# A change to a kernel

A Trainium2 kernel in raw Bass. Each change is traced through the code before it is run; then its result is given, and at the end why.

## The inputs

From the reference program:

~~~python
D_MODEL = 1024
BATCH = 1
SEQ = 512
DEPTH = 1
N_HEADS = 16
HEAD_DIM = D_MODEL // N_HEADS
N_MIXERS = 2
CHUNK = 64
LEFT_CHUNKS = 8
BAND = (LEFT_CHUNKS + 1) * CHUNK
REL_CLIP = 128
N_REL = (CHUNK - 1) + REL_CLIP + 1
Q_BLOCK = 128
D_FF = int(math.ceil(D_MODEL * 8 / 3 / 256) * 256)
N_A_LAYERS = (DEPTH + N_MIXERS - 1) // N_MIXERS
RMS_EPS = 1e-6
N_BRANCH = 4
BRANCH_WIDTH = 512
EPS = 1e-6
GM_GROUPS = 4
GM_CHUNK = 128
GM_GROUP_DIM = BRANCH_WIDTH // GM_GROUPS
DSA_HEADS = 4
DSA_HEAD_DIM = BRANCH_WIDTH // DSA_HEADS
DSA_LATENT = 128
IDX_HEADS = 4
IDX_DIM = 64
TOPK_MAX = 256
CONV_WIDTH = 3
FOX_HEADS = 4
FOX_HEAD_DIM = BRANCH_WIDTH // FOX_HEADS
W = BRANCH_WIDTH
IN_SPLITS = (
    W, W, W,
    W, DSA_LATENT, IDX_HEADS * IDX_DIM, IDX_DIM, IDX_HEADS, W,
    W, W, W, W,
    W, W, W, FOX_HEADS, W,
    N_BRANCH * D_MODEL,
)
IN_WIDTH = sum(IN_SPLITS)
_drawn_inputs = setup_inputs
def setup_inputs(seed=0):
    out = dict(first_inputs(seed))
    for name, value in second_inputs(seed + 1).items():
        if name != "x":
            out[name + "_2"] = value
    return out
def setup_inputs(seed=0):
    import zlib
    import numpy as np
    out = dict(_drawn_inputs(seed))
    spreads = {}
    factors = {'g_post_mix': 3.314,
     'g_pre_ffn': 3.199,
     'g_post_ffn': 4.819,
     'norm_g_2': 4.023,
     'gm_ln_g_2': 28.183,
     'gm_ln_b_2': 64.0,
     'gm_b_s_2': 6.193,
     'dsa_kv_g_2': 22.882,
     'dsa_w_uk_2': 4.159,
     'fox_b_f_2': 50.424}
    for name, (base, spread) in spreads.items():
        noise = np.random.default_rng([zlib.crc32(name.encode()), seed]).standard_normal(out[name].shape)
        drawn = base * np.exp(spread * noise) if base else spread * noise
        out[name] = __import__('jax').numpy.asarray(drawn.astype(out[name].dtype))
    for name, factor in factors.items():
        out[name] = (out[name] * factor).astype(out[name].dtype)
    return out
~~~

## The kernel

This version passes the check below. Parts that the changes do not touch are left out, as marked.

~~~python
from contextlib import ExitStack
import numpy as np
import concourse.bass as bass
from concourse import mybir
F32 = mybir.dt.float32
F32R = mybir.dt.float32r
ACT = mybir.ActivationFunctionType
ALU = mybir.AluOpType
AX_X = mybir.AxisListType.X
P = 128
S = 512
TT = S // P
D = 1024
KD = D // P
# ... lines 15 to 21 stand in the diff
QUADS = 2
QK2 = GU[0] // 2
ST = S // 2
W = 512
KW = W // P
# ... lines 27 to 31 left out
NEG = -1e30
# ... lines 33 to 35 left out
RING = 2
PARTS = 4
# ... lines 38 to 49 left out
QK_HEADS = P // HD
WHOLE, SUM_1, SUM_2, PLAIN_22, SUM_3, PLAIN_21, SUM_4 = range(7)
# ... lines 52 to 58 stand in the diff
    def add(name, blocks, uses):
        nonlocal n, e, open_blocks
# ... lines 61 to 108 left out
FIRST, USE, DONE = plan()
N_OPERANDS = len(DONE)
def places():
    slot, loads, at, ordinary, count = {}, {}, {}, 0, [0] * 4
# ... lines 113 to 116 left out
        loads[b] = count[where]
# ... lines 118 to 133 left out
    split_at, last = {}, {}
    for b in range(N_OPERANDS):
        split_at[b] = RING if b == FIRST["a_v"][0] else (b - (b > FIRST["a_v"][0])) % RING
        last[b] = max((o for o in range(b) if split_at[o] == split_at[b]), default=None)
    return slot, loads, at, split_at, last
SLOT, LOADS, STREAM_AT, SPLIT_AT, BEFORE = places()
N_BLOCKS = len(STREAM_AT)
UNITS = [("mha", h, t) for h in range(HEADS) for t in range(TT)]
UNITS += [("fox", h, t) for h in range(BH) for t in range(TT)]
UNITS += [("dsa", h, t) for h in range(BH) for t in range(TT)]
U_FOX = HEADS * TT
U_DSA = U_FOX + BH * TT
# ... lines 146 to 162 left out
def build(nc, dram, out):
    ctx = ExitStack()
    with ctx:
        def sb(name, shape, dt=F32):
            return ctx.enter_context(nc.sbuf_tensor(name, shape, dt))
        def sem(name):
            return ctx.enter_context(nc.semaphore(name))
# ... lines 170 to 172 left out
        xT_hi = sb("xT_hi", [P, KD, S], F32R)
        xT_lo = sb("xT_lo", [P, KD, S], F32R)
# ... lines 175 to 192 left out
        negmax = sb("negmax", [P, 4])
        psums = sb("psums", [P, 4])
# ... lines 195 to 202 left out
        def view(at, *shape):
            n = int(np.prod(shape))
            v = arena[:, at:at + n]
            if len(shape) == 2:
                v = v.rearrange("p (a b) -> p a b", b=shape[1])
            if len(shape) == 3:
                v = v.rearrange("p (a b c) -> p a b c", b=shape[1], c=shape[2])
            return v
        SOFT = 9992
# ... lines 212 to 222 stand in the diff
        xn = view(4096, 2, D)
        junk = view(6144, D)
        sg = view(7168, 2, S)
# ... lines 226 to 272 left out
        pair = (slice(0, HD), slice(HD, P))
        mT_hi, mT_lo = act_hi[:, KW:3 * KW, :], act_lo[:, KW:3 * KW, :]
        bank = [ctx.enter_context(nc.psum_tensor(f"bank{i}", [P, S], F32)) for i in range(4)]
        sc = [ctx.enter_context(nc.psum_tensor(f"sc{i}", [P, S], F32)) for i in range(2)]
        tp = ctx.enter_context(nc.psum_tensor("tp", [P, S], F32))
        ob = ctx.enter_context(nc.psum_tensor("ob", [P, S], F32))
# ... lines 279 to 283 left out
        w_half = [sem(f"w_half{i}") for i in range(RING)]
        first_gain = sem("first_gain")
        w_rounded, w_split, w_used = sem("w_rounded"), sem("w_split"), sem("w_used")
        bank_full = sem("bank_full")
        bank_free = [sem(f"bank_free{i}") for i in range(4)]
        x_tile = [sem(f"x_tile{t}") for t in range(TT)]
        gains_loaded, gpost_loaded, const_loaded = sem("gains_loaded"), sem("gpost_loaded"), sem("const_loaded")
        x2_spilled, x2_loaded, aconst_loaded, out_stored = sem("x2_spilled"), sem("x2_loaded"), sem("aconst_loaded"), sem("out_stored")
# ... lines 292 to 305 stand in the diff
        o_free, o_rounded = sem("o_free"), sem("o_rounded")
        olat_ready, ydsa_ready = sem("olat_ready"), sem("ydsa_ready")
# ... lines 308 to 324 left out
        def freed(e):
            return bank_free[e % 4], e // 4 + 1
# ... lines 327 to 336 left out
        def step(steps, n):
            for _ in range(n):
                next(steps, None)
        def step_between(steps, n, *others):
            for _ in range(n):
                next(steps, None)
                for other in others:
                    next(other, None)
# ... lines 345 to 359 left out
        O_FOX = HEADS // 2
# ... lines 361 to 363 left out
        def _(sp):
            def load(b):
                where = SLOT[b]
                if b >= RING:
                    before = max(o for o in range(b) if SLOT[o] == where)
                    for f in range(QUADS):
                        if before == FIRST[f"quad{f}"] + PLAIN_22:
                            sp.wait_ge(w_summed, 4 * f + 3)
                    sp.wait_ge(w_split, PARTS * (before + 1))
                sp.dma_start(w_raw[where], stream[STREAM_AT[b], :, :]).then_inc(w_loaded[where], 16)
            def loads(b, end):
                for o in range(b, end):
                    load(o)
# ... lines 377 to 395 left out
            sp.dma_start(g_first[:, :], dram["g_first"].partition_broadcast(P)).then_inc(first_gain, 16)
# ... lines 397 to 399 left out
            sp.dma_start(x_sb[:, 3, :], x_tok[:, 3, :]).then_inc(x_tile[3], 16)
            sp.dma_start(g_post[:, :], dram["g_post_mix"].partition_broadcast(P)).then_inc(gpost_loaded, 16)
# ... lines 402 to 408 stand in the diff
                loads(FIRST[f"gu{f}"], FIRST[f"quad{f}"])
                load_quad(f)
            loads(FIRST["gu2"], FIRST["gu2"] + 2)
            sp.wait_ge(lhs_split, len(LHS) * QK2 * QUADS)
            sp.dma_start(g_post[:, :], dram["g_post_ffn"].partition_broadcast(P)).then_inc(gpost_loaded, 16)
            sp.dma_start(g_first[:, :], dram["norm_g"].partition_broadcast(P)).then_inc(gains_loaded, 16)
# ... lines 415 to 418 left out
            sp.dma_start(g_post[:, 0:W], dram["ln_g"].partition_broadcast(P)).then_inc(gpost_loaded, 16)
            sp.dma_start(g_post[:, W:2 * W], dram["ln_b"].partition_broadcast(P)).then_inc(gpost_loaded, 16)
# ... lines 421 to 446 left out
        def _(pool):
# ... lines 448 to 456 left out
            def reciprocal_roots(*names):
                for n, (name, _) in enumerate(NORMS):
# ... lines 459 to 473 stand in the diff
            nc.gpsimd.memset(tri, 1.0).then_inc(tri_made, 1)
            pool.wait_ge(tri_made, 1)
# ... lines 476 to 488 left out
        def _(act):
            def split_parts(b):
                if b >= N_OPERANDS:
                    return
                if b >= RING:
                    if b in LOADS:
                        act.wait_ge(w_loaded[SLOT[b]], 16 * LOADS[b])
                    for f in range(QUADS):
                        if b - FIRST[f"quad{f}"] in (SUM_1, SUM_2, SUM_3, SUM_4):
                            act.wait_ge(w_summed, 4 * f + 1 + (SUM_1, SUM_2, SUM_3, SUM_4).index(b - FIRST[f"quad{f}"]))
                    if BEFORE[b] is not None:
                        block_done(act, BEFORE[b])
                    else:
                        act.wait_ge(folded, 8 * (QUADS + 1))
                for i in range(PARTS):
                    if b < RING and i in (0, PARTS // 2):
                        act.wait_ge(w_loaded[b] if i else w_half[b], 16)
                    cols = part_columns(i)
                    nc.scalar.activation(w_hi[SPLIT_AT[b]][:, cols], w_raw[SLOT[b]][:, cols], ACT.Copy).then_inc(w_rounded, 1)
                    yield
            def split(b):
                step(split_parts(b), PARTS)
            def read_out(dst, e, func=ACT.Copy):
                act.wait_ge(bank_full, e + 1)
                nc.scalar.activation(dst, bank[e % 4][:, :], func).then_inc(bank_free[e % 4], 1)
# ... lines 514 to 525 left out
            def norms(r, squares_b, early, late=None):
# ... lines 527 to 559 left out
                    squares_x(3)
# ... lines 561 to 606 stand in the diff
            parts = split_parts(0)
# ... lines 608 to 624 left out
            for h in range(2):
                b = FIRST[f"v{h}"]
# ... lines 627 to 670 stand in the diff
            split(FIRST["wo0"] + 3)
            def squares_wo1(t):
                act.wait_ge(bank_full, USE["wo1"] + t + 1)
                sum_squares("post1b", t, bank[(USE["wo1"] + t) % 4][:, :])
            norms(1, squares_wo1, FIRST["wo1"] + 2, FIRST["wo1"] + 3)
            def round_lhs(f, p, *names):
                for name in names:
                    if name in sums:
                        act.wait_ge(x_summed, 4 * (QK2 * f + p) + 1 + ("s3", "s1", "s2", "s4").index(name))
                    nc.scalar.activation(lhs_hi[name][:, p, :], lhs_raw[name], ACT.Copy).then_inc(lhs_rounded, 1)
# ... lines 681 to 918 left out
        def _(dve):
            def split_parts(b):
                if b >= N_OPERANDS:
                    return
                for i in range(PARTS):
                    dve.wait_ge(w_rounded, PARTS * b + i + 1)
                    cols = part_columns(i)
                    nc.vector.tensor_tensor(w_lo[SPLIT_AT[b]][:, cols], w_raw[SLOT[b]][:, cols], w_hi[SPLIT_AT[b]][:, cols].bitcast(F32),
                                            ALU.subtract).then_inc(w_split, 1)
                    yield
            def split(b):
                step(split_parts(b), PARTS)
# ... lines 931 to 969 left out
            def norms(r, src, add_b, gain_b, early, late=None):
# ... lines 971 to 1002 left out
                else:
# ... lines 1004 to 1030 left out
                    split_xT(pre, 2)
                    scale(3)
# ... lines 1033 to 1040 stand in the diff
                        s = s_ring[:, i % 4, 0:nk]
                        if kind == "fox":
# ... lines 1043 to 1070 stand in the diff
                        dve.wait_ge(p_ready, u + 1)
                        nc.vector.reciprocal(rinv[:, u % 4:u % 4 + 1], psums[:, u % 4:u % 4 + 1]).then_inc(rinv_ready, 1)
                        dve.wait_ge(rinv_ready, u + 1)
                        nc.vector.tensor_scalar(s_ring[:, u % 4, 0:nk], s_ring[:, u % 4, 0:nk], rinv[:, u % 4:u % 4 + 1], None,
                                                ALU.mult).then_inc(pn_ready, 1)
                    if o_done_early and lo <= i - 5 < hi:
                        o_done_early(i - 5)
                    yield
# ... lines 1079 to 1100 left out
            def pair_out(u):
                if u % (2 * TT) == 2 * TT - 1:
                    hp = u // (2 * TT)
# ... lines 1104 to 1136 stand in the diff
                dve.wait_ge(sumsq_done, SCOL["post1" + "ab"[h], t] + 1)
# ... lines 1138 to 1145 stand in the diff
            split(FIRST["wo0"] + 3)
            norms(1, m_sb, lambda t: None, lambda t: gain_wo(1, t), FIRST["wo1"] + 2, FIRST["wo1"] + 3)
            def add_down(h, t):
                e = USE[f"down{h}"] + t
                dve.wait_ge(folded, 8 + 16)
                dve.wait_ge(bank_full, e + 1)
                part = m_sb[:, t, W * h:W * h + W]
                nc.vector.tensor_tensor(part, part, bank[e % 4][:, :], ALU.add).then_inc(bank_free[e % 4], 1)
            def gain_down(h, t):
                dve.wait_ge(gpost_loaded, 32)
                dve.wait_ge(*freed(USE[f"down{h}"] + t))
# ... lines 1157 to 1526 left out
        def _(pe):
# ... lines 1528 to 1537 left out
            def feature_chunk(b, e, c, kc, rhs_hi, rhs_lo, tok=slice(0, S), full=True, steps=None, at=(), arriving=False):
                for k in range(kc):
# ... lines 1540 to 1544 left out
                    if full and k == kc - 1:
                        last.then_inc(bank_full, 1)
                    if k in at:
                        step(steps, 1)
            def feature_major(b, e, chunks, kc, rhs_hi, rhs_lo, steps=None, at=((),) * 4):
                for c in range(chunks):
                    open_bank(e + c)
                    feature_chunk(b, e + c, c, kc, rhs_hi, rhs_lo, steps=steps, at=at[c], arriving=c == 0)
# ... lines 1553 to 1565 stand in the diff
                        w = slice(at, at + wid)
                        tok = slice(P * t, P * t + P)
                        last = product(bank[(e + t) % 4][:, 0:wid], lhs_hi[:, k0 + k, tok], lhs_lo[:, k0 + k, tok], w_hi[SPLIT_AT[b]][:, w],
                                       w_lo[SPLIT_AT[b]][:, w], k0 + k == 0, k0 + k == total - 1)
                        if k == kc - 1 and i == len(counts) - 1:
                            last.then_inc(bank_full, 1)
                        if k == kc - 1 and i < len(counts) - 1 and t == TT - 1:
                            last.then_inc(w_used, 1)
                        if after:
                            after(i, t, k)
# ... lines 1576 to 1584 left out
            def tiles_ready(name, t):
                pe.wait_ge(xT_split, 2 * (TT * pre_use[name] + t))
# ... lines 1587 to 1591 left out
            def first_products():
# ... lines 1593 to 1606 left out
                def rest_of_w(i, t):
                    for k in range(KW):
                        if t == 0:
                            pe.wait_ge(w_split, PARTS * i + k + 1)
                        tok = slice(P * t, P * t + P)
# ... lines 1612 to 1638 left out
                for i in (0, 1):
# ... lines 1640 to 1646 stand in the diff
                    if i < hi:
                        kind, h, t = UNITS[i]
                        score_parts, _ = operands(h, t)
                        if i >= 2:
                            if UNITS[i - 2][0] == "fox":
                                pe.wait_ge(sc_free, i - 2 - U_FOX + 1)
                            else:
                                pe.wait_ge(s_ready, i - 1)
                        for n, (q, k) in enumerate(score_parts):
                            last = nc.tensor.matmul(sc[i % 2][:, 0:P * (t + 1)], q, k, start=n == 0, stop=n == len(score_parts) - 1)
                        last.then_inc(sc_ready, 1)
                    if lo <= i - 3 < hi:
                        u = i - 3
                        t = UNITS[u][2]
                        pe.wait_ge(pn_ready, u + 1)
                        if u >= 1:
                            pe.wait_ge(pT_ready, u)
# ... lines 1664 to 1680 stand in the diff
            def keep_warm(n):
                for _ in range(n):
                    nc.tensor.matmul(bank[3][:, 0:P], ident[:, :], ident[:, :], start=True, stop=True)
# ... lines 1684 to 1686 left out
            transpose_tile("pre0", 1, (0,))
            first_products()
# ... lines 1689 to 1719 stand in the diff
                for t in (2, 3):
                    transpose_tile("pre1", t)
                    yield
            last_tiles = last_transposes()
            for half in range(2):
                tok = slice(S // 2 * half, S // 2 * half + S // 2)
                for i in range(2):
# ... lines 1727 to 1732 left out
                    for c in range(2):
                        if half == 0:
                            open_bank(e + c)
                        at = ((), (((6,), (4,))[c]))[i] if half == 0 else ()
                        feature_chunk(b, e + c, c, KD, xT_hi, xT_lo, tok, full=half == 1, steps=last_tiles, at=at,
                                      arriving=half == 0 and c == 0)
            def quad(f):
                b = FIRST[f"quad{f}"]
                last_uses = USE[f"gu{f + 1}"] - 4
                for i, name in enumerate(LHS):
                    o, where = b + i, QUAD_BANK[i]
                    opens = where not in QUAD_BANK[:i]
                    for r in range(2):
# ... lines 1746 to 1749 left out
                        for k in range(QK2):
                            if r == 0:
                                pe.wait_ge(w_split, PARTS * o + k + 1)
                                pe.wait_ge(lhs_split, lhs_at(f, k if name == "a11" else QK2 - 1, name))
                            tok = slice(P * r, P * r + P)
# ... lines 1755 to 1757 left out
            for f in range(QUADS + 1):
                for i in range(0 if f else 2, GU[f]):
# ... lines 1760 to 1773 stand in the diff
            def small_products():
# ... lines 1775 to 1799 left out
                for t in range(1, TT):
                    for h in range(IDX_H):
                        n = PREP_IDX + IDX_H * (t - 1) + h
                        pe.wait_ge(prep_free, n - 1)
                        tok, keys = slice(P * t, P * t + P), slice(0, P * (t + 1))
# ... lines 1805 to 1846 left out
            fox = attention(U_FOX, U_DSA, fox_operands, TT, lambda g: pe.wait_ge(o_free, O_FOX + g), lambda g: None)
# ... lines 1848 to 1856 left out
            def dsa_finish(g):
                pe.wait_ge(olat_ready, g + 1)
                nc.tensor.matmul(ob[:, :], wuv[:, g, :], olat, start=True, stop=True).then_inc(ydsa_ready, 1)
# ... lines 1860 to 1866 left out
            pe.wait_ge(prep_free, N_PREP)
# ... lines 1868 to 1874 stand in the diff
            token_major(FIRST["out1"], USE["out1"], (4, 4), W, mT_hi, mT_lo, order=[(i, t) for i in range(2) for t in range(TT - 1)])
            tok = slice(P * (TT - 1), P * TT)
            for part in range(2):
                e = USE["out1"] + TT - 1 + part
                open_bank(e)
                for k in range(KD):
                    b, at = FIRST["out1"] + k // KW, W * (k % KW) + W // 2 * part
# ... lines 1882 to 1884 left out
                last.then_inc(bank_full, 1)
def pack_rows(w, rows, cols):
    part = w[rows][:, cols].reshape(-1, P, len(cols)).transpose(1, 0, 2)
    chunks = max(part.shape[1], KD // 2)
    out = np.zeros((P, chunks, BLK // chunks), w.dtype)
    out[:, :part.shape[1], :len(cols)] = part
    return out.reshape(P, BLK)
def weight_stream(a):
    blocks = []
    r = lambda *x: np.concatenate([np.arange(*p) for p in x])
    w_qkv, w_in = a["w_qkv"][0], a["w_in_2"][0]
    every = np.arange(D)
    def token_blocks(w, rows, cols, step=4):
        for k in range(0, len(rows), step * P):
            blocks.append(pack_rows(w, rows[k:k + step * P], cols))
# ... lines 1900 to 1906 stand in the diff
    w_down, at = a["w_down"][0], 0
    for f, count in enumerate(GU):
        for i in range(at, at + count):
# ... lines 1910 to 1939 left out
    for br in ORDER:
        n = BRANCH[br]
        for half in range(2):
            for i in range(2):
                at = col["gates"][0] + D * n + W * half + 256 * i
# ... lines 1945 to 1948 left out
    assert len(blocks) == N_BLOCKS, (len(blocks), N_BLOCKS)
    return np.stack(blocks)
def kernel(**inputs):
# ... lines 1952 to 1958 stand in the diff
        "bias": a["rel_bias"][0][:, clip],
# ... lines 1960 to 1971 left out
    feeds, dram = {}, {}
    for name, v in arrays.items():
        v = np.ascontiguousarray(v)
        feeds[f"in_{name}"] = v
        dram[name] = nc.dram_tensor(f"in_{name}", v.shape, mybir.dt.from_np(v.dtype), kind="ExternalInput").ap()
# ... lines 1977 to 1980 left out
~~~

## The check

Each version is built for the chip and then run in the instruction-level simulator with its race detector on. The run must end, and the outputs must be finite and agree with the reference within bounds. A version can fail by a data race, a semaphore race, a deadlock, NaN or inf, wrong values, a read of memory that it has not written, or a refusal by the build. The simulator fills memory that was never written with NaN and refuses most reads of bytes that still belong to an earlier tile. The race detector takes semaphore waits and drains, with what follows from them, as order. Queue order serves between TensorE's matmuls and transposes, except in the row-tile case below; on another engine it does not order a compute instruction's write after an earlier compute instruction's read, whatever the distance. It also counts as data races, when nothing orders them, two engines on one PSUM bank and 32-partition quadrant, reads included; two matmuls from different row tiles of one tiling mode into one bank and quadrant; and two Pool instructions in which different Q7 cores both read or both write the same 16 partitions, the cores being counted from each operand's start partition. A wait on an engine's compute instruction covers its earlier compute instructions. Most reads of SBUF or PSUM bytes last written under another tensor's name are refused, padding included.

## Change 1, to the kernel above

~~~diff
--- before.py
+++ after.py
@@ -15,7 +15,7 @@
 HEADS, HD = 16, 64
 CHUNK = 64
 REL_CLIP = 128
-BIAS_W = 2 * P
+BIAS_W = S
 FF = 2816
 FC = FF // P
 GU = (8, 8, 6)
@@ -52,7 +52,8 @@
 LHS = ("a11", "s1", "s2", "s4", "s3", "a12", "a22")
 LHS_STEP = {"a11": 0, "s3": 1, "s1": 2, "s2": 3, "s4": 4, "a12": 5, "a22": 6}
 QUAD_BANK = (0, 2, 1, 2, 1, 0, 1)
-MHA_AT, MHA_FIRST_AT, PAIR_AT, ONE_AT = (2, 4, 6, 7), (3, 5, 7), (0, 4), (0,)
+MHA_AT, MHA_FIRST_AT, PAIR_AT, ONE_AT = (1, 3, 5, 7), (3, 5, 7), (0, 4), (0,)
+TAIL_AT = (0, 2, 3, 5, 6, 8, 10, 11, 13, 14), (0, 2, 4, 5, 7, 8)
 SMALL_AT = (((0, 1, 3, 4, 6), (0, 3, 5, 7)), ((0, 3, 6), (0, 4)), ((0, 4), (0, 4)), ((), ()))
 def plan():
     first, use, done, n, e, open_blocks = {}, {}, [], 0, 0, 0
@@ -212,11 +213,11 @@
         q_st = [act_hi[:, KD + 2 * i:KD + 2 * i + 2, :] for i in range(2)]
         k_st = [act_lo[:, KD + 2 * i:KD + 2 * i + 2, :] for i in range(2)]
         k_lo = [[part[:, KD - 2 + i, :] for part in (act_hi, act_lo)] for i in range(2)]
-        v_wide = view(0, TT, HEADS * P)
-        v_place = [v_wide[:, t, :].rearrange("p (a w) -> p a w", w=2 * P) for t in range(TT)]
-        biases = view(8192, 4, BIAS_W)
+        v = view(0, TT, HEADS * HD)
+        biases = [view(at, BIAS_W) for at in (SOFT + 4 * S, SOFT + 5 * S, SOFT + 6 * S, 9088)]
         s_ring = view(SOFT, 4, S)
         pT = view(SOFT + 4 * S, 3, S)
+        head_pT_at = [4096 + 1664 * i for i in range(3)]
         oT_hi, oT_lo = act_hi[:, 0:KD, :], act_lo[:, 0:KD, :]
         m_sb = view(0, TT, D)
         m_gained = view(9216, TT, D)
@@ -292,14 +293,14 @@
         latent_loaded = sem("latent_loaded")
         cum_stored, cum_loaded = sem("cum_stored"), sem("cum_loaded")
         qi_rounded, ki_rounded = sem("qi_rounded"), sem("ki_rounded")
-        v_zeroed = sem("v_zeroed")
         masks_made, ident_made, tri_made = sem("masks_made"), sem("ident_made"), sem("tri_made")
         sumsq_done, var_begun, var_done, rstd_done = sem("sumsq_done"), sem("var_begun"), sem("var_done"), sem("rstd_done")
         gained, x_updated, xn_done = sem("gained"), sem("x_updated"), sem("xn_done")
         xpose_done, xT_rounded, xT_split = sem("xpose_done"), sem("xT_rounded"), sem("xT_split")
         bias_loaded = [sem(f"bias_loaded{i}") for i in range(4)]
         bias_ready = sem("bias_ready")
-        q_rounded, k_rounded, first_split = sem("q_rounded"), sem("k_rounded"), sem("first_split")
+        q_rounded, k_rounded, first_split, k_split = sem("q_rounded"), sem("k_rounded"), sem("first_split"), sem("k_split")
+        k_doubled = [sem(f"k_doubled{c}") for c in range(QK_HEADS)]
         sc_ready, sc_free, part_done, s_ready = sem("sc_ready"), sem("sc_free"), sem("part_done"), sem("s_ready")
         max_ready, p_ready, rinv_ready, pn_ready = sem("max_ready"), sem("p_ready"), sem("rinv_ready"), sem("pn_ready")
         tp_ready, pT_ready, pv_done = sem("tp_ready"), sem("pT_ready"), sem("pv_done")
@@ -402,7 +403,17 @@
             sp.dma_start(kvg[:, :], dram["kvg"].partition_broadcast(P)).then_inc(const_loaded, 16)
             sp.dma_start(bf[:, :], dram["bf"].partition_broadcast(P)).then_inc(const_loaded, 16)
             sp.dma_start(convw[:, :, :], dram["convw"]).then_inc(const_loaded, 16)
-            loads(RING, FIRST["gu0"])
+            loads(RING, FIRST["qk0"] + 3)
+            for i in range(HEADS // QK_HEADS):
+                for c in range(QK_HEADS):
+                    if c:
+                        sp.wait_ge(*freed(USE[f"qk{i}"]))
+                    else:
+                        sp.wait_ge(k_split, i + 1)
+                    for k in (k_st[i % 2][:, c, :], k_lo[i % 2][c]):
+                        sp.dma_start(k[pair[1 - c], :].bitcast(F32), k[pair[c], :].bitcast(F32)).then_inc(k_doubled[c], 16)
+                load(FIRST[f"qk{i}"] + 3)
+            loads(FIRST["wo0"] + 3, FIRST["gu0"])
             sp.wait_ge(xn_done, 2 * TT)
             sp.dma_start(g_first[:, :], dram["g_pre_ffn"].partition_broadcast(P)).then_inc(gains_loaded, 16)
             for f in range(QUADS):
@@ -459,15 +470,10 @@
                     if name in names:
                         pool.wait_ge(var_done, n + 1)
                         nc.gpsimd.tensor_tensor(rstd[:, n:n + 1], var[:, n:n + 1], minus_half[:, :], ALU.pow).then_inc(rstd_done, 1)
-            for t in (0, 1):
-                nc.gpsimd.memset(v_wide[:, t, :], 0.0).then_inc(v_zeroed, 1)
             reciprocal_roots("pre0")
-            pool.wait_ge(xpose_done, 2 * TT)
-            for t in (2, 3):
-                nc.gpsimd.memset(v_wide[:, t, :], 0.0).then_inc(v_zeroed, 1)
             for h in range(HEADS):
                 pool.wait_ge(bias_loaded[h % 4], 16 * (h // 4 + 1))
-                nc.gpsimd.memset(biases[0:CHUNK, h % 4, BIAS_W - CHUNK:BIAS_W], NEG).then_inc(bias_ready, 1)
+                nc.gpsimd.memset(biases[h % 4][0:CHUNK, BIAS_W - CHUNK:BIAS_W], NEG).then_inc(bias_ready, 1)
             reciprocal_roots("post1", "pre1")
             reciprocal_roots("post2", "pre2")
             pool.wait_ge(x_updated, 2 * TT)
@@ -561,46 +567,49 @@
                 round_xT(name, 3)
             def attention(lo, hi, o_done):
                 for i in range(lo, hi + 7):
-                    if lo <= i - 6 < hi:
-                        o_done(i - 6)
+                    u = i - 7 if lo < U_FOX else i - 6
+                    if lo <= u < hi:
+                        o_done(u)
                     if i < hi:
                         kind, h, t = UNITS[i]
                         nk = P * (t + 1)
                         if kind == "mha" and t == 0:
                             bias_load(h + 2)
-                        if kind == "fox" or (kind == "mha" and t >= 2):
+                        if kind == "fox":
                             act.wait_ge(sc_ready, i + 1)
-                            if i >= 4:
-                                act.wait_ge(tp_ready, i - 3)
-                        if kind == "mha" and t >= 2:
-                            act.wait_ge(bias_ready, h + 1)
-                            nc.scalar.activation(s_ring[:, i % 4, 0:nk - BIAS_W], sc[i % 2][:, 0:nk - BIAS_W], ACT.Identity,
-                                                 bias=biases[:, h % 4, 0:1], scale=HD ** -0.5).then_inc(part_done, 1)
-                        if kind == "fox":
+                            act.wait_ge(tp_ready, i - 3)
                             nc.scalar.activation(s_ring[:, i % 4, 0:nk], sc[i % 2][:, 0:nk], ACT.Identity,
                                                  bias=cumq[:, t, h:h + 1], scale=BD ** -0.5).then_inc(sc_free, 1)
                     if lo <= i - 1 < hi:
                         u = i - 1
                         nk = P * (UNITS[u][2] + 1)
-                        act.wait_ge(max_ready, u + 1)
+                        if u < U_FOX:
+                            act.wait_ge(s_ready, u + 1)
+                        else:
+                            act.wait_ge(max_ready, u - U_FOX + 1)
                         if u >= 4:
                             act.wait_ge(rinv_ready, u - 3)
                         nc.scalar.activation(s_ring[:, u % 4, 0:nk], s_ring[:, u % 4, 0:nk], ACT.Exp, bias=negmax[:, u % 4:u % 4 + 1],
-                                             accum_out=psums[:, u % 4:u % 4 + 1]).then_inc(p_ready, 1)
+                                             scale=-1.0 if u < U_FOX else 1.0, accum_out=psums[:, u % 4:u % 4 + 1]).then_inc(p_ready, 1)
                     if lo <= i - 3 < hi:
                         u = i - 3
-                        nk = P * (UNITS[u][2] + 1)
+                        kind, h, t = UNITS[u]
+                        nk = P * (t + 1)
                         act.wait_ge(tp_ready, u + 1)
-                        if u >= 3:
+                        if kind == "mha":
+                            if h >= 3:
+                                act.wait_ge(pv_done, 2 * TT * ((h - 3) // 2 + 1))
+                            nc.scalar.activation(view(head_pT_at[h % 3] + P * t, t + 1, 3 * P)[:, :, 0:P], tp[:, 0:nk].rearrange("p (j s) -> p j s", s=P),
+                                                 ACT.Copy).then_inc(pT_ready, 1)
+                        else:
                             act.wait_ge(pv_done, u - 2)
-                        nc.scalar.activation(pT[:, u % 3, 0:nk], tp[:, 0:nk], ACT.Copy).then_inc(pT_ready, 1)
+                            nc.scalar.activation(pT[:, u % 3, 0:nk], tp[:, 0:nk], ACT.Copy).then_inc(pT_ready, 1)
                     yield
             def bias_load(h):
                 if h < HEADS:
                     if h >= 4:
                         act.wait_ge(s_ready, TT * (h - 3))
-                        act.wait_ge(part_done, 2 * (h - 3))
-                    act.dma_start(biases[:, h % 4, :], dram["bias"][h, :, :]).then_inc(bias_loaded[h % 4], 16)
+                    act.dma_start(biases[h % 4], dram["bias"][h, :, :]).then_inc(bias_loaded[h % 4], 16)
             def first_squares(t):
                 act.wait_ge(x_tile[t], 16)
                 sum_squares("pre0", t, x_sb[:, t, :])
@@ -627,44 +636,40 @@
                 split(b + 2)
                 for t in range(TT):
                     e = USE[f"v{h}"] + t
-                    act.wait_ge(v_zeroed, TT)
-                    act.wait_ge(bank_full, e + 1)
-                    for c in range(QK_HEADS):
-                        last = nc.scalar.activation(v_place[t][:, 4 * h:4 * h + 4, (P + HD) * c:(P + HD) * c + HD],
-                                                    bank[e % 4][:, :].rearrange("p (a w) -> p a w", w=P)[:, :, HD * c:HD * c + HD], ACT.Copy)
-                    last.then_inc(bank_free[e % 4], 1)
+                    read_out(v[:, t, W * h:W * h + W], e)
                 split(b + 3)
             def pair_out(u):
                 if u % (2 * TT) == 2 * TT - 1:
                     act.wait_ge(pv_done, u + 1)
                     nc.scalar.activation(oT_hi[:, u // (2 * TT), :], ob[:, :], ACT.Copy).then_inc(o_rounded, 1)
             def queries_out(i):
+                e = USE[f"qk{i}"] + 1
+                for c in range(2):
+                    act.wait_ge(bank_full, e + 1)
+                    nc.scalar.activation(q_st[i % 2][pair[c], c, :], bank[e % 4][pair[c], :], ACT.Copy, scale=HD ** -0.5).then_inc(q_rounded, 1)
+                    yield
+            def keys_out(i):
                 e = USE[f"qk{i}"]
                 for c in range(2):
                     act.wait_ge(bank_full, e + 1)
-                    nc.scalar.activation(q_st[i % 2][pair[c], c, :], bank[e % 4][pair[c], :], ACT.Copy).then_inc(q_rounded, 1)
-                    yield
-            def keys_out(i):
-                e = USE[f"qk{i}"] + 1
-                for c in range(2):
-                    act.wait_ge(bank_full, e + 1)
-                    for place in range(2):
-                        nc.scalar.activation(k_st[i % 2][pair[place], c, :], bank[e % 4][pair[c], :], ACT.Copy).then_inc(k_rounded, 1)
+                    nc.scalar.activation(k_st[i % 2][pair[c], c, :], bank[e % 4][pair[c], :], ACT.Copy).then_inc(k_rounded, 1)
                     yield
             mha = attention(0, U_FOX, pair_out)
+            step(keys_out(0), 2)
             step(queries_out(0), 2)
-            step(keys_out(0), 2)
-            keys, parts = iter(()), split_parts(FIRST["qk0"] + 2)
+            queries, parts = iter(()), split_parts(FIRST["qk0"] + 2)
             for i in range(1, HEADS // QK_HEADS):
+                step(queries, 1)
+                step_between(mha, len(MHA_FIRST_AT if i == 1 else MHA_AT), queries, parts)
+                keys = keys_out(i)
                 step(keys, 1)
-                step_between(mha, len(MHA_FIRST_AT if i == 1 else MHA_AT), keys, parts)
-                queries = queries_out(i)
-                step(queries, 1)
-                step_between(mha, len(MHA_AT), queries, parts)
-                keys, parts = keys_out(i), split_parts(FIRST[f"qk{i}"] + 2)
-            step(keys, 1)
-            step_between(mha, 4 * TT, keys, parts)
-            split(FIRST["wo0"] + 2)
+                step_between(mha, len(MHA_AT), keys, parts)
+                queries, parts = queries_out(i), split_parts(FIRST[f"qk{i}"] + 2)
+            step(queries, 1)
+            step_between(mha, len(TAIL_AT[0]), queries, parts)
+            parts = split_parts(FIRST["wo0"] + 2)
+            step_between(mha, len(TAIL_AT[1]), parts)
+            step(parts, PARTS)
             for t in range(TT):
                 act.wait_ge(bank_full, USE["wo0"] + t + 1)
                 sum_squares("post1a", t, bank[(USE["wo0"] + t) % 4][:, :])
@@ -1033,8 +1038,9 @@
                 split_xT(pre, 3)
             def attention(lo, hi, o_done, o_done_early=None):
                 for i in range(lo, hi + 7):
-                    if o_done and lo <= i - 6 < hi:
-                        o_done(i - 6)
+                    u = i - 7 if lo < U_FOX else i - 6
+                    if o_done and lo <= u < hi:
+                        o_done(u)
                     if i < hi:
                         kind, h, t = UNITS[i]
                         nk = P * (t + 1)
@@ -1043,28 +1049,27 @@
                             dve.wait_ge(sc_free, i - U_FOX + 1)
                             dve.wait_ge(cum_loaded, 16)
                             nc.vector.tensor_tensor(s, s, negcumk[:, h, 0:nk], ALU.add).then_inc(part_done, 1)
-                            dve.wait_ge(part_done, HEADS * 2 + i - U_FOX + 1)
+                            dve.wait_ge(part_done, i - U_FOX + 1)
                             nc.vector.tensor_tensor(s[:, nk - P:nk], s[:, nk - P:nk], cmask[:, :], ALU.add).then_inc(s_ready, 1)
                         else:
                             dve.wait_ge(sc_ready, i + 1)
                             if i >= 4:
                                 dve.wait_ge(tp_ready, i - 3)
                         if kind == "mha":
-                            w = min(nk, BIAS_W)
                             dve.wait_ge(bias_ready, h + 1)
-                            if t >= 2:
-                                dve.wait_ge(part_done, 2 * h + t - 1)
-                            nc.vector.scalar_tensor_tensor(out=s[:, nk - w:nk], in0=sc[i % 2][:, nk - w:nk], scalar=HD ** -0.5,
-                                                           in1=biases[:, h % 4, BIAS_W - w:BIAS_W], op0=ALU.mult,
-                                                           op1=ALU.add).then_inc(s_ready, 1)
+                            if i >= 4:
+                                dve.wait_ge(p_ready, i - 3)
+                            nc.vector.tensor_tensor_reduce(out=s, in0=sc[i % 2][:, 0:nk], in1=biases[h % 4][:, BIAS_W - nk:BIAS_W], scale=-1.0,
+                                                           scalar=-NEG, op0=ALU.add, op1=ALU.min,
+                                                           accum_out=negmax[:, i % 4:i % 4 + 1]).then_inc(s_ready, 1)
                         if kind == "dsa":
                             nc.vector.scalar_tensor_tensor(out=s, in0=sc[i % 2][:, 0:nk], scalar=BD ** -0.5,
                                                            in1=cmask[:, :] if t == 0 else sel[t], op0=ALU.mult,
                                                            op1=ALU.add).then_inc(s_ready, 1)
-                        dve.wait_ge(s_ready, i + 1)
-                        if i >= 4:
+                        if kind != "mha":
+                            dve.wait_ge(s_ready, i + 1)
                             dve.wait_ge(p_ready, i - 3)
-                        nc.vector.reduce_max(negmax[:, i % 4:i % 4 + 1], s, AX_X, negate=True).then_inc(max_ready, 1)
+                            nc.vector.reduce_max(negmax[:, i % 4:i % 4 + 1], s, AX_X, negate=True).then_inc(max_ready, 1)
                     if lo <= i - 1 < hi:
                         u = i - 1
                         nk = P * (UNITS[u][2] + 1)
@@ -1104,33 +1109,32 @@
                     dve.wait_ge(o_rounded, hp + 1)
                     nc.vector.tensor_tensor(oT_lo[:, hp, :], ob[:, :], oT_hi[:, hp, :].bitcast(F32), ALU.subtract).then_inc(o_free, 1)
             def queries_split(i):
-                e, q = USE[f"qk{i}"], q_st[i % 2]
+                e, q = USE[f"qk{i}"] + 1, q_st[i % 2]
                 for c in range(2):
                     dve.wait_ge(q_rounded, 2 * i + c + 1)
-                    nc.vector.tensor_tensor(q[pair[1 - c], c, :], bank[e % 4][pair[c], :], q[pair[c], c, :].bitcast(F32), ALU.subtract)\
+                    nc.vector.scalar_tensor_tensor(out=q[pair[1 - c], c, :], in0=bank[e % 4][pair[c], :], scalar=HD ** -0.5,
+                                                   in1=q[pair[c], c, :].bitcast(F32), op0=ALU.mult, op1=ALU.subtract)\
                         .then_inc(bank_free[e % 4] if c else first_split, 1)
                     yield
             def keys_split(i):
-                e, k = USE[f"qk{i}"] + 1, k_st[i % 2]
+                e, k = USE[f"qk{i}"], k_st[i % 2]
                 for c in range(2):
-                    dve.wait_ge(k_rounded, 4 * i + 2 * c + 2)
-                    for place in range(2):
-                        last = nc.vector.tensor_tensor(k_lo[i % 2][c][pair[place], :], bank[e % 4][pair[c], :], k[pair[c], c, :].bitcast(F32),
-                                                       ALU.subtract)
-                    last.then_inc(bank_free[e % 4] if c else first_split, 1)
+                    dve.wait_ge(k_rounded, 2 * i + c + 1)
+                    nc.vector.tensor_tensor(k_lo[i % 2][c][pair[c], :], bank[e % 4][pair[c], :], k[pair[c], c, :].bitcast(F32), ALU.subtract)\
+                        .then_inc(bank_free[e % 4] if c else k_split, 1)
                     yield
             mha = attention(0, U_FOX, pair_out)
+            step(keys_split(0), 2)
             step(queries_split(0), 2)
-            step(keys_split(0), 2)
-            keys, parts = iter(()), split_parts(FIRST["qk0"] + 2)
+            queries, parts = iter(()), split_parts(FIRST["qk0"] + 2)
             for i in range(1, HEADS // QK_HEADS):
+                step(queries, 1)
+                step_between(mha, len(MHA_FIRST_AT if i == 1 else MHA_AT), queries, parts)
+                keys = keys_split(i)
                 step(keys, 1)
-                step_between(mha, len(MHA_FIRST_AT if i == 1 else MHA_AT), keys, parts)
-                queries = queries_split(i)
-                step(queries, 1)
-                step_between(mha, len(MHA_AT), queries, parts)
-                keys, parts = keys_split(i), split_parts(FIRST[f"qk{i}"] + 2)
-            step(keys, 1)
+                step_between(mha, len(MHA_AT), keys, parts)
+                queries, parts = queries_split(i), split_parts(FIRST[f"qk{i}"] + 2)
+            step(queries, 1)
             def gain_wo(h, t):
                 e = USE[f"wo{h}"] + t
                 dve.wait_ge(gpost_loaded, 16)
@@ -1138,8 +1142,10 @@
                 part = slice(W * h, W * h + W)
                 nc.vector.tensor_tensor(m_sb[:, t, part], bank[e % 4][:, :], g_post[:, part], ALU.mult).then_inc(bank_free[e % 4], 1)
                 dve.wait_ge(*freed(e))
-            step_between(mha, 4 * TT, keys, parts)
-            split(FIRST["wo0"] + 2)
+            step_between(mha, len(TAIL_AT[0]), queries, parts)
+            parts = split_parts(FIRST["wo0"] + 2)
+            step_between(mha, len(TAIL_AT[1]), parts)
+            step(parts, PARTS)
             for t in range(TT):
                 begin_variance("post1", t)
                 gain_wo(0, t)
@@ -1553,13 +1559,14 @@
             def token_major(first, e, counts, wid, lhs_hi, lhs_lo, before=None, after=None, order=None):
                 blocks = first if isinstance(first, tuple) else tuple(range(first, first + len(counts)))
                 total = sum(counts)
-                for i, t in order or [(i, t) for i in range(len(counts)) for t in range(TT)]:
+                for i, t, *some in order or [(i, t) for i in range(len(counts)) for t in range(TT)]:
                     b, kc, k0 = blocks[i], counts[i], sum(counts[:i])
+                    ks = some[0] if some else range(kc)
                     if i == 0:
                         open_bank(e + t)
                     if before:
-                        before(i, t)
-                    for k in range(kc):
+                        before(i, t, ks)
+                    for k in ks:
                         if t == 0:
                             pe.wait_ge(w_split, PARTS * b + (k + 1 if kc <= PARTS else PARTS))
                         at = BLK // max(kc, KD // 2) * k
@@ -1640,7 +1647,7 @@
                     high(i, 3)
                     rest_of_x(i, 3)
                     rest_of_w(i, 3)
-            def attention(lo, hi, operands, group, begin, finish, joined=False):
+            def attention(lo, hi, operands, group, begin, finish, joined=None):
                 for i in range(lo, hi + 7):
                     if lo <= i - 6 < hi and (i - 6 - lo) % group == group - 1:
                         finish((i - 6 - lo) // group)
@@ -1664,17 +1671,20 @@
                         for j in range(t + 1):
                             last = nc.tensor.transpose(tp[:, P * j:P * j + P], s_ring[:, u % 4, P * j:P * j + P], ident[:, :])
                         last.then_inc(tp_ready, 1)
-                    if lo <= i - 5 < hi:
+                    if joined and lo <= i - 5 < hi and (i - 5 - lo) % group == group - 1:
+                        pe.wait_ge(pT_ready, i - 4)
+                        joined((i - 5 - lo) // group, (0,))
+                    if joined and lo <= i - 6 < hi and (i - 6 - lo) % group == group - 1:
+                        joined((i - 6 - lo) // group, range(1, TT)).then_inc(pv_done, group)
+                    if not joined and lo <= i - 5 < hi:
                         u = i - 5
                         _, h, t = UNITS[u]
                         _, (vals, dst) = operands(h, t)
                         pe.wait_ge(pT_ready, u + 1)
-                        place = (u - lo) % group
-                        if place == 0:
+                        if (u - lo) % group == 0:
                             begin((u - lo) // group)
                         for j in range(t + 1):
-                            last = nc.tensor.matmul(dst, vals(j), pT[:, u % 3, P * j:P * j + P], start=j == 0 and (place == 0 or not joined),
-                                                    stop=j == t and (place == group - 1 or not joined))
+                            last = nc.tensor.matmul(dst, vals(j), pT[:, u % 3, P * j:P * j + P], start=j == 0, stop=j == t)
                         last.then_inc(pv_done, 1)
                     yield
             pe.wait_ge(ident_made, 2)
@@ -1689,31 +1699,38 @@
             token_major(FIRST["v1"], USE["v1"], (4, 4), W, xT_hi, xT_lo)
             def mha_operands(h, t):
                 i, c = h // QK_HEADS, h % QK_HEADS
+                if t == 0:
+                    pe.wait_ge(k_doubled[c], 32 * (i + 1))
                 if t == 0 and c == 0:
-                    pe.wait_ge(first_split, 2 * i + 2)
+                    pe.wait_ge(first_split, i + 1)
                 if t == 0 and c == 1:
-                    pe.wait_ge(*freed(USE[f"qk{i}"]))
                     pe.wait_ge(*freed(USE[f"qk{i}"] + 1))
                 tok, keys = slice(P * t, P * t + P), slice(0, P * (t + 1))
-                return (((q_st[i % 2][:, c, tok], k_st[i % 2][:, c, keys]), (q_st[i % 2][:, c, tok], k_lo[i % 2][c][:, keys])),
-                        (lambda j: v_wide[:, j, P * h:P * h + P], ob[:, tok]))
-            def mha_begin(g):
-                if g == 0:
+                return ((q_st[i % 2][:, c, tok], k_st[i % 2][:, c, keys]), (q_st[i % 2][:, c, tok], k_lo[i % 2][c][:, keys])), None
+            def mha_values(g, key_tiles):
+                if key_tiles[0] == 0 and g == 0:
                     for e in range(USE["v0"], USE["qk0"]):
                         pe.wait_ge(*freed(e))
-                else:
+                if key_tiles[0] == 0 and g:
                     pe.wait_ge(o_free, g)
-            mha = attention(0, U_FOX, mha_operands, 2 * TT, mha_begin, lambda g: None, joined=True)
+                for j in key_tiles:
+                    for c in range(QK_HEADS):
+                        h = QK_HEADS * g + c
+                        at = head_pT_at[h % 3] + S * j
+                        last = nc.tensor.matmul(ob[pair[c], P * j:S], v[:, j, HD * h:HD * h + HD], view(at, S - P * j), start=j == 0, stop=j == TT - 1)
+                return last
+            mha = attention(0, U_FOX, mha_operands, 2 * TT, None, lambda g: None, joined=mha_values)
             for i in range(HEADS // QK_HEADS):
                 at = (((), ()), (MHA_FIRST_AT, MHA_AT), (MHA_AT, MHA_AT))[min(i, 2)]
                 feature_major(FIRST[f"qk{i}"], USE[f"qk{i}"], 2, KD, xT_hi, xT_lo, mha, at)
-            def heads_ready(i, t):
+            def heads_ready(i, t, ks):
                 if t == 0:
-                    pe.wait_ge(o_free, HEADS // 4 * (i + 1))
+                    pe.wait_ge(o_free, HEADS // 4 * i + ks[-1] + 1)
             def last_heads(i, t, k):
-                if i == 0:
+                if KW * t + k in TAIL_AT[0] if i == 0 else 3 * t + k in TAIL_AT[1] and k < 3:
                     step(mha, 1)
-            token_major(FIRST["wo0"], USE["wo0"], (4, 4), W, oT_hi, oT_lo, heads_ready, last_heads)
+            token_major(FIRST["wo0"], USE["wo0"], (4, 4), W, oT_hi, oT_lo, heads_ready, last_heads,
+                        [(0, t, range(KW)) for t in range(TT)] + [(1, t, range(3)) for t in range(TT)] + [(1, t, (3,)) for t in range(TT)])
             token_major(FIRST["wo1"], USE["wo1"], (4, 4), W, oT_hi, oT_lo, after=transposes_at("pre1", {(0, 2, 3): 0, (1, 2, 2): 1}),
                         order=((0, 0), (1, 0), (0, 1), (1, 1), (0, 2), (0, 3), (1, 2), (1, 3)))
             def last_transposes():
@@ -1760,14 +1777,14 @@
                     feature_major(FIRST[f"gu{f}"] + i, USE[f"gu{f}"] + 2 * i, 2, KD, xT_hi, xT_lo)
                 if f < QUADS:
                     quad(f)
-            def gated_ready(i, t):
+            def gated_ready(i, t, ks):
                 if t == 0:
                     pe.wait_ge(act_split, 3 * (i + 1))
             token_major(FIRST["down0"], USE["down0"], (3, 3), W, act_hi, act_lo, gated_ready)
             token_major(FIRST["down1"], USE["down1"], (3, 3), W, act_hi, act_lo,
                         after=transposes_at("pre2", {(1, 2, 2): 0, (1, 3, 2): 1}),
                         order=((0, 0), (0, 1), (1, 0), (1, 1), (0, 2), (0, 3), (1, 2), (1, 3)))
-            token_major(FIRST["a_v"], USE["a_v"], (4, 4), W, xT_hi, xT_lo, lambda i, t: tiles_ready("pre2", t + 1) if i == 0 else None,
+            token_major(FIRST["a_v"], USE["a_v"], (4, 4), W, xT_hi, xT_lo, lambda i, t, ks: tiles_ready("pre2", t + 1) if i == 0 else None,
                         transposes_at("pre2", {(1, 1, 0): 2, (0, 2, 2): 3}), ((0, 0), (0, 1), (1, 0), (1, 1), (0, 2), (1, 2), (0, 3), (1, 3)))
             token_major(FIRST["cwf"], USE["cwf"], (KD,), P + IDX_D + IDX_H + BH, xT_hi, xT_lo)
             feature_major(FIRST["qi"], USE["qi"], 2, KD, xT_hi, xT_lo)
@@ -1868,7 +1885,7 @@
             dsa = attention(U_DSA, N_UNITS, dsa_operands, TT, lambda g: pe.wait_ge(o_free, O_DSA + g), dsa_finish)
             for br in ORDER:
                 gates(br)
-            def merged_ready(i, t):
+            def merged_ready(i, t, ks):
                 if t == 0:
                     pe.wait_ge(merged_split, 4 * (i + 1))
             token_major(FIRST["out0"], USE["out0"], (4, 4), W, mT_hi, mT_lo, merged_ready)
@@ -1900,7 +1917,7 @@
     for h in range(2):
         token_blocks(w_qkv, every, r((2 * D + W * h, 2 * D + W * h + W)))
     for i in range(HEADS // QK_HEADS):
-        blocks.append(pack_rows(w_qkv, every, r((P * i, P * i + P), (D + P * i, D + P * i + P))))
+        blocks.append(pack_rows(w_qkv, every, r((D + P * i, D + P * i + P), (P * i, P * i + P))))
     for h in range(2):
         token_blocks(a["w_o"][0], every, r((W * h, W * h + W)))
     gu = np.stack([a["w_gate"][0].reshape(D, FC, P), a["w_up"][0].reshape(D, FC, P)], 2).reshape(D, 2 * FF)
@@ -1952,7 +1969,7 @@
     import concourse.bacc as bacc
     from concourse.bass_utils import run_bass_kernel_spmd
     a = {k: np.asarray(v) for k, v in inputs.items()}
-    clip = np.clip(P + np.arange(P)[:, None] - np.arange(BIAS_W)[None, :], 1 - CHUNK, REL_CLIP) + CHUNK - 1
+    clip = np.clip(BIAS_W - P + np.arange(P)[:, None] - np.arange(BIAS_W)[None, :], 1 - CHUNK, REL_CLIP) + CHUNK - 1
     arrays = {
         "weights": weight_stream(a),
         "x": a["x"][0],
~~~

### Trace

**Step 1. Hunks in order.**
- Constants: `BIAS_W` 256→512, `MHA_AT` respaced, `TAIL_AT` new.
- Arena: `v_wide` becomes `v` (0..4096), `biases` four places, `head_pT_at` three places of 1664.
- Semaphores: `v_zeroed` removed, `k_split` and `k_doubled[2]` added.
- SP: DMAs copy each key half to the other 64 partitions, interleaved with weight loads.
- Pool: zeroing of `v_wide` removed; bias mask reindexed.
- ACT: mha score part removed, Exp with scale -1, pT copied into a per-head layout, plain `v` copy, keys before queries.
- DVE: `tensor_tensor_reduce` for mha, keys copied once, query scaling, new tail.
- PE: `token_major` takes k subsets, PV per head pair into halves of `ob`, new `wo0` order.
- Host: column order in `blocks`, wider `clip`.

**Step 2. Arena places.** `v` ends at 4·1024 = 4096. The heads start at 4096, 5760 and 7424 and end at 9088. `biases[3]` is 9088..9600, below SOFT = 9992. The others are 12040..13576, exactly the `pT` ring that only the later fox and dsa units use. Old code zeroed 0..4096 with no wait, so that range was free early. `xn` and `junk` inside 4096..7168 were finished through transposes and `xT` before any score exists. No overlap of live data is visible in printed lines.

**Step 3. pT layout.** ACT writes tile t at `head_pT_at + P*t` with stride 384 per key tile: base + 128t + 384j. PE reads at base + 512j with width 512 − 128j, so query tile t lies at 512j + 128(t − j), the same address. At j = 3 the end is 1536 + 128 = 1664. Matching.

**Step 4. PV accumulation.** Outputs are `ob[pair[c], P*j:S]`: M = 64 at partition 0 or 64. Do the two `start` matmuls clear each other? The Trainium skill's PSUM page puts a zero region at bank × written quadrants; these are quadrants 0–1 and 2–3, so they are separate. j = 0 covers all 512 columns and later j add. K is always 128, so there is a single row tile.

**Step 5. Ring of three heads.** Head 3 reuses head 0: ACT waits `pv_done` 8, given by pair 0. Head 5 reuses head 2: (5−3)//2+1 = 2, wait 16, pair 1. PE finishes pair 0 at step i = 13, and ACT needs it at i = 15 (u = 12). There is no cycle. ACT `o_done` moved to i − 7, one step after the PE's i − 6. The `then_inc(pv_done, group)` adds 8 and keeps the fox count `u - 2` consistent.

**Step 6. Mha arithmetic.** DVE writes −(score + bias), and the minimum with start 1e30 gives −max. Exp with scale −1 gives exp(s − max). `q` carries HD^-0.5 = 1/8, exact in both parts. `in1=biases[h % 4][:, BIAS_W - nk:BIAS_W]` with offset 384 + row − col equals query − key for every t. `max_ready` now counts from U_FOX, and `part_done` for fox begins at 1. `negmax` reuse has `dve.wait_ge(p_ready, i - 3)`; `s` reuse has `tp_ready`. PE reuse of `sc` waits `s_ready`. These agree.

**Step 7. Tail count.** The generator has 64 + 7 = 71 steps. The loop gives 7 + 6·8 = 55, then 10 + 6 = 71 on ACT, DVE and PE. PE runs pair 7's second PV part at i = 69, tail step 15, before the `(1, 0, (3,))` entry that waits `o_free` 4 + 3 + 1 = 8. `heads_ready` for range(3) waits 7, reached at i = 62. `bank_full` fires at k = 3 of i = 1. ACT's split of `wo0+2` waits for `wo0`'s `w_used`, which PE posts at t = 3, k = 3 before the second tail list. No cycle.

**Step 8. SP order.** Each qk pair is one block. `load(FIRST[qk_i]+3)` brings qk3 after pair 0's DMAs, while keys of pair 3 come much later. The i = 7 iteration loads `wo0+2`, then `wo0+3` onward. No block is skipped or loaded twice.

**Step 9. Key data for the DMAs.** c = 0 waits `k_split` i + 1, from DVE after ACT's rounding. c = 1 waits for the key bank to be freed, by DVE's second split. Both sources are ready. WAR for slot i%2: pair 2's writes follow `bank_full` of a chunk after unit 8, so pair 0's score reads are over.

**Step 10. `k_doubled[c]` counts.** Two DMAs of 16 per pair; PE waits `32 * (i + 1)`. Can a later pair's increments fill an earlier wait? For c = 0, pair 1 is waited for at unit 8, inside the keys chunk of qk2 (units 7, 8, 9, 10). DMA(2) needs `bank_full` of that chunk, so it comes after the wait. Safe.

For c = 1, pair 0 is waited for (≥ 32) at unit 4. In qk1 PE runs units 0–2 in the keys chunk and 3, 4, 5, 6 in the queries chunk, so unit 4's wait stands after the keys chunk's `bank_full`. DVE after that chunk does `step(keys, 1)` (c = 0), mha step 3, then keys c = 1 with `bank_free`. Step 3 needs only `sc_ready` 4, a head-0 score. SP then passes `sp.wait_ge(*freed(USE[f"qk{i}"]))` for i = 1 and issues DMA(1) c = 1 on `k_doubled[1]`, with nothing having waited for DMA(0) c = 1.

So 32 can be met by 16 of pair 0 plus 16 of pair 1. Pair 1 against pair 2 repeats it: unit 12 waits 64 in qk2's queries chunk, while DMA(2) c = 1 needs only DVE's step 11.

**Step 11. Does something else order the two?** Between them SP runs `load(FIRST[f"qk{i}"] + 3)`, whose waits are on `w_split`, and the c = 0 wait on `k_split`. PE's c = 0 wait covers only the other semaphore. Sharing SP's queue gives nothing: the DMA page says completion is not FIFO per issuing engine and that two DMAs in flight on one semaphore can pass a wait early. The gap stands. In time the early DMA normally lands first, so values would likely be right; the fault is one of ordering.

**Step 12. Weighing.** Layout, counts, tail and arithmetic close. The unclosed place is `k_doubled[1]`: from pair 0 onward the wait `32 * (i + 1)` can be met by the next pair's increments, with no ordered wait between. The data race on the mirrored key halves follows from the same gap. The legality of `tensor_tensor_reduce` and of the increment of 8 rests on unseen builder behaviour. The forecast is a semaphore race at the c = 1 key copies.

Verdict before the run: it fails with a semaphore race (chance of passing: 36 in 100).

### Result

The version failed with a semaphore race.

~~~text
SemaphoreRace: SP (I-87) increments semaphore 154:k_doubled1 from 32 to 48 and is not ordered after PE (I-6334)'s wait for it >= 32, which can be met by SP (I-79) (incremented it to 16), SP (I-80) (incremented it to 32) and also by SP (I-80) (incremented it to 32) and this update: on hardware the wait may pass after either.
~~~

## Trying a fix

Step 10 found it: I-79 and I-80 are pair 0's copies for c = 1, I-87 is pair 1's first, and I-6334's wait for 32 precedes neither. SP must wait for the earlier pair's full count before issuing; this needs no new semaphore.

~~~diff
--- before.py
+++ after.py
@@ -411,4 +411,6 @@
                     else:
                         sp.wait_ge(k_split, i + 1)
+                    if i:
+                        sp.wait_ge(k_doubled[c], 32 * i)
                     for k in (k_st[i % 2][:, c, :], k_lo[i % 2][c]):
                         sp.dma_start(k[pair[1 - c], :].bitcast(F32), k[pair[c], :].bitcast(F32)).then_inc(k_doubled[c], 16)
~~~

Before pair i's copies SP waits until `k_doubled[c]` holds 32 * i, so every later increment is ordered after the ones PE's wait counted. The awaited DMAs were issued earlier by SP and depend on nothing later, so no cycle arises. The count matches two copies of 16 per pair. What remains is a second fault that the first hid, in the arena places, the `tensor_tensor_reduce` or the tail; the printed lines show none. Chance of passing: 85 in 100.

The patched version passed the check.

The run confirms the cause: with the wait `32 * i` no semaphore race is left, and it was not run on a chip. The patch cures the fault and gives up the overlap of two pairs' c = 1 copies; for c = 0 that order was not needed. The try's "precedes neither" misstates the gap: the wait counts I-79 and I-80, and I-87 had to be ordered after it or after them. The forecast's possible second fault did not show.

## Why change 1 failed

By the race detector's rule, an increment that could stand in for one that a wait counts must be ordered after that wait, or after the increments it counted; the message names I-87 as such an increment. Before the change no DMA copied keys: ACT and DVE wrote both halves, and PE waited for them. On a chip it could go wrong: the Trainium skill's DMA page reports stale reads when two in-flight DMAs share a semaphore. PE could multiply with stale key halves.

The trace in hindsight. The forecast was right, by the right cause. Step 10 decided it, and step 11 rightly refused SP's queue as order.

Step 10 is false in "Step 3 needs only `sc_ready` 4": that DVE step also waits `p_ready` 3 (and `bias_ready` 1), and ACT's rounding of c = 1 follows its wait for `tp_ready` 1. None of these needs PE to have passed unit 4's wait, so the gap remains. Its "needs only DVE's step 11" likewise leaves out ACT's rounding of c = 1, which follows `tp_ready` 9; PE posts that before unit 12's wait.

The tail count 55 + 10 + 6 = 71 and the pT addresses recount correctly. The data race named in step 12 is the same gap; the patched version lacks it. Its pass also settles the doubt over `tensor_tensor_reduce` and the increment of 8 for the check.

To carry over. When successive DMAs of a pipeline add to one semaphore, check that each round's wait has passed, or its full count has arrived, before the next round's DMA can be issued. If two rounds can be in flight, give each its own semaphore, or make the issuer wait for the earlier round's full count first.
